# Double-buffered half-swap for the rotary embedding in the heads block, with one DMA semaphore per buffer

A Trainium2 kernel in raw Bass, reviewed for correctness before it was run.

## The reference

~~~python
import jax
import jax.numpy as jnp
from jax import lax
import numpy as np
D_MODEL = 1024
BATCH = 1
SEQ = 1024
DEPTH = 1
HEAD_DIM = 64
N_HEADS = D_MODEL // HEAD_DIM
N_HEADS_SB = N_HEADS // 2
N_HEADS_DIL = N_HEADS - N_HEADS_SB
D_SB = N_HEADS_SB * HEAD_DIM
D_DIL = N_HEADS_DIL * HEAD_DIM
D_IN = 3 * D_SB + 3 * D_DIL
D_FF = 2816
DILATED_PATTERNS = ((128, 1), (512, 4), (2048, 16))
BLOCK = 128
ROPE_THETA = 10000.0
RMS_EPS = 1e-6
HALF_STEP = 0.5
kernel_name = 'hybrid_stickbreak_dilated_macaron'
def rmsnorm(x, gain):
    xf = x.astype(jnp.float32)
    y = xf * lax.rsqrt(jnp.mean(xf * xf, axis=-1, keepdims=True) + RMS_EPS)
    return (y * gain.astype(jnp.float32)).astype(x.dtype)
def swiglu(x, w_gate, w_up, w_down):
    return (jax.nn.silu(x @ w_gate) * (x @ w_up)) @ w_down
def rotary(t, positions):
    half = t.shape[-1] // 2
    inv_freq = ROPE_THETA ** (-jnp.arange(half, dtype=jnp.float32) / half)
    ang = positions.astype(jnp.float32)[:, None] * inv_freq[None, :]
    cos, sin = jnp.cos(ang), jnp.sin(ang)
    tf = t.astype(jnp.float32)
    t1, t2 = tf[..., :half], tf[..., half:]
    return jnp.concatenate([t1 * cos - t2 * sin, t2 * cos + t1 * sin], axis=-1).astype(t.dtype)
def split_heads(t, n_heads):
    b, s, _ = t.shape
    return t.reshape(b, s, n_heads, HEAD_DIM).transpose(0, 2, 1, 3)
def merge_heads(t):
    b, h, s, d = t.shape
    return t.transpose(0, 2, 1, 3).reshape(b, s, h * d)
def stick_breaking_attention(q, k, v):
    b, h, s, d = q.shape
    nb = s // BLOCK
    scale = d ** -0.5
    qb = q.reshape(b, h, nb, BLOCK, d).transpose(2, 0, 1, 3, 4)
    key_pos = jnp.arange(s)
    def one_block(args):
        q_blk, blk = args
        q_pos = blk * BLOCK + jnp.arange(BLOCK)
        z = jnp.einsum('bhqd,bhkd->bhqk', q_blk, k, preferred_element_type=jnp.float32) * scale
        mask = key_pos[None, :] < q_pos[:, None]
        log_beta = jax.nn.log_sigmoid(z)
        log_stay = jnp.where(mask, jax.nn.log_sigmoid(-z), 0.0)
        later = lax.cumsum(log_stay, axis=3, reverse=True) - log_stay
        weights = jnp.where(mask, jnp.exp(log_beta + later), 0.0)
        return jnp.einsum('bhqk,bhkd->bhqd', weights.astype(v.dtype), v)
    out = lax.map(one_block, (qb, jnp.arange(nb)))
    return out.transpose(1, 2, 0, 3, 4).reshape(b, h, s, d)
def _dilated_pattern(q, k, v, window, dilation):
    b, h, s, d = q.shape
    span = window // dilation
    n_comp = s // dilation
    nb = n_comp // BLOCK
    def to_blocks(t):
        t = t.reshape(b, h, n_comp, dilation, d).transpose(0, 1, 3, 2, 4)
        return t.reshape(b, h, dilation, nb, BLOCK, d)
    def with_previous(t):
        prev = jnp.pad(t, ((0, 0), (0, 0), (0, 0), (1, 0), (0, 0), (0, 0)))[:, :, :, :-1]
        return jnp.concatenate([prev, t], axis=4)
    qb = to_blocks(q)
    kb = with_previous(to_blocks(k))
    vb = with_previous(to_blocks(v))
    z = jnp.einsum('bhcnqd,bhcnkd->bhcnqk', qb, kb, preferred_element_type=jnp.float32) * (d ** -0.5)
    q_idx = jnp.arange(BLOCK)[:, None] + BLOCK
    k_idx = jnp.arange(2 * BLOCK)[None, :]
    dist = q_idx - k_idx
    band = (dist >= 0) & (dist <= span)
    has_prev = (jnp.arange(nb) > 0)[:, None, None] | (k_idx >= BLOCK)[None]
    valid = band[None] & has_prev
    z = jnp.where(valid, z, -jnp.inf)
    m = jnp.max(z, axis=-1, keepdims=True)
    p = jnp.exp(z - m)
    denom = jnp.sum(p, axis=-1, keepdims=True)
    o = jnp.einsum('bhcnqk,bhcnkd->bhcnqd', p, vb.astype(jnp.float32)) / denom
    lse = m + jnp.log(denom)
    def from_blocks(t):
        e = t.shape[-1]
        t = t.reshape(b, h, dilation, n_comp, e).transpose(0, 1, 3, 2, 4)
        return t.reshape(b, h, s, e)
    return from_blocks(o), from_blocks(lse)
def dilated_mixture_attention(q, k, v):
    s = q.shape[2]
    outs, lses = [], []
    for window, dilation in DILATED_PATTERNS:
        unit = BLOCK * dilation
        s_pad = -(-s // unit) * unit
        pad = ((0, 0), (0, 0), (0, s_pad - s), (0, 0))
        o, lse = _dilated_pattern(jnp.pad(q, pad), jnp.pad(k, pad), jnp.pad(v, pad), window, dilation)
        outs.append(o[:, :, :s])
        lses.append(lse[:, :, :s])
    alpha = jax.nn.softmax(jnp.stack(lses), axis=0)
    return jnp.sum(alpha * jnp.stack(outs), axis=0).astype(q.dtype)
def token_mixer(h, w_in, sb_out_norm, dil_out_norm, w_out):
    seq = h.shape[1]
    proj = h @ w_in
    cuts = [D_SB, 2 * D_SB, 3 * D_SB, 3 * D_SB + D_DIL, 3 * D_SB + 2 * D_DIL]
    q_sb, k_sb, v_sb, q_dl, k_dl, v_dl = jnp.split(proj, cuts, axis=-1)
    positions = jnp.arange(seq)
    o_sb = stick_breaking_attention(split_heads(q_sb, N_HEADS_SB), split_heads(k_sb, N_HEADS_SB),
                                    split_heads(v_sb, N_HEADS_SB))
    o_dl = dilated_mixture_attention(rotary(split_heads(q_dl, N_HEADS_DIL), positions),
                                     rotary(split_heads(k_dl, N_HEADS_DIL), positions),
                                     split_heads(v_dl, N_HEADS_DIL))
    merged = jnp.concatenate([rmsnorm(merge_heads(o_sb), sb_out_norm),
                              rmsnorm(merge_heads(o_dl), dil_out_norm)], axis=-1)
    return merged @ w_out
def setup_inputs(seed: int = 0) -> dict:
    key = jax.random.key(seed)
    ks = jax.random.split(key, 16)
    def normal(k, shape, scale):
        return jax.random.normal(k, shape, jnp.float32) * scale
    def gain(k, shape):
        return 1.0 + 0.02 * jax.random.normal(k, shape, jnp.float32)
    dm, df = D_MODEL ** -0.5, D_FF ** -0.5
    return {
        'x': normal(ks[0], (BATCH, SEQ, D_MODEL), 1.0),
        'ffn1_norm': gain(ks[1], (DEPTH, D_MODEL)),
        'ffn1_w_gate': normal(ks[2], (DEPTH, D_MODEL, D_FF), dm),
        'ffn1_w_up': normal(ks[3], (DEPTH, D_MODEL, D_FF), dm),
        'ffn1_w_down': normal(ks[4], (DEPTH, D_FF, D_MODEL), df),
        'mix_norm': gain(ks[5], (DEPTH, D_MODEL)),
        'w_in': normal(ks[6], (DEPTH, D_MODEL, D_IN), dm),
        'sb_out_norm': gain(ks[7], (DEPTH, D_SB)),
        'dil_out_norm': gain(ks[8], (DEPTH, D_DIL)),
        'w_out': normal(ks[9], (DEPTH, D_MODEL, D_MODEL), dm),
        'ffn2_norm': gain(ks[10], (DEPTH, D_MODEL)),
        'ffn2_w_gate': normal(ks[11], (DEPTH, D_MODEL, D_FF), dm),
        'ffn2_w_up': normal(ks[12], (DEPTH, D_MODEL, D_FF), dm),
        'ffn2_w_down': normal(ks[13], (DEPTH, D_FF, D_MODEL), df),
        'final_norm': gain(ks[14], (D_MODEL,)),
    }
def reference(x, ffn1_norm, ffn1_w_gate, ffn1_w_up, ffn1_w_down, mix_norm, w_in, sb_out_norm,
              dil_out_norm, w_out, ffn2_norm, ffn2_w_gate, ffn2_w_up, ffn2_w_down, final_norm):
    for layer in range(DEPTH):
        x = x + HALF_STEP * swiglu(rmsnorm(x, ffn1_norm[layer]), ffn1_w_gate[layer],
                                   ffn1_w_up[layer], ffn1_w_down[layer])
        x = x + token_mixer(rmsnorm(x, mix_norm[layer]), w_in[layer], sb_out_norm[layer],
                            dil_out_norm[layer], w_out[layer])
        x = x + HALF_STEP * swiglu(rmsnorm(x, ffn2_norm[layer]), ffn2_w_gate[layer],
                                   ffn2_w_up[layer], ffn2_w_down[layer])
    return rmsnorm(x, final_norm)
_drawn_inputs = setup_inputs
def setup_inputs(seed=0):
    import zlib
    import numpy as np
    out = dict(_drawn_inputs(seed))
    spreads = {}
    factors = {'ffn1_norm': 5.052,
     'sb_out_norm': 5.703,
     'dil_out_norm': 5.956,
     'ffn2_norm': 8.0,
     'final_norm': 2.873}
    for name, (base, spread) in spreads.items():
        noise = np.random.default_rng([zlib.crc32(name.encode()), seed]).standard_normal(out[name].shape)
        drawn = base * np.exp(spread * noise) if base else spread * noise
        out[name] = jnp.asarray(drawn.astype(out[name].dtype))
    for name, factor in factors.items():
        out[name] = (out[name] * factor).astype(out[name].dtype)
    return out
~~~

## The kernel before

This version passed the check below.

Parts that the change does not touch are left out, as marked.

~~~python
from contextlib import ExitStack
import numpy as np
import concourse.bass as bass
from concourse import mybir
F32 = mybir.dt.float32
F32R = mybir.dt.float32r
ALU = mybir.AluOpType
ACT = mybir.ActivationFunctionType
P = 128
SEQ = 1024
D = 1024
DFF = 2816
HEAD = 64
HALF = 512
TT = SEQ // P
KT = D // P
CH = 2
PAIRS = 4
GROUP = D // 2
EPS = 1e-6
SCALE = HEAD ** -0.5
NEG = -1e30
class Norm:
# ... lines 24 to 70 left out
    def lo_part(self, dve, r, bank):
        half, f = r // 2, 4 * (r % 2)
        for j in range(4):
            cols = slice(half * HALF, (half + 1) * HALF)
            dve.wait_ge(self.hi, 4 * r + j + 1)
            dve.scalar_tensor_tensor(out=self.xn_lo[:, f + j, cols], in0=self.b.ps[:, bank + j, :],
                                     scalar=self.gain[:, f + j:f + j + 1],
                                     in1=self.xn_hi[:, f + j, cols].bitcast(F32),
                                     op0=ALU.mult, op1=ALU.subtract).then_inc(self.lo, 1)
def address(eng, value):
    return value if isinstance(value, int) else eng.snap(value)
NP = DFF // (2 * P)
A11, A12, S1, S2, S3, A22, S4 = range(7)
KINDS = 7
PRODUCTS_A = 2 * KINDS
PRODUCTS_ALL = PRODUCTS_A * NP
RING = 8
BANK_OF = (0, 2, 4, 0, 0, 0, 4)
OPENS = (True, True, True, False, False, False, False)
SUM_AT = {S1: 0, S3: 2, S2: 4, S4: 6}
# ... lines 91 to 93 left out
DOWN = ((H11, "w00", 0, True, (0, 0)), (H21, "w10", 4, True, (0, 0)), (HS2, T2_AT, 0, False, (0, 1)),
        (HS1, T1_AT, 4, True, (1, 1)), (HS3, T3_AT, 0, False, (1, 1)), (HS4, "w11", 4, False, (0, 1)),
        (H22, T4_AT, 0, False, (1, 0)))
STEPS_B = len(DOWN) * NP
SLOTS_B = 6
AHEAD = 6
def ffn_block(nc, b, sem, tag, weights, norm, next_norm, t, scratch, x_src, store, load_x=False, next_weights=None,
              final_gain=None):
    with ExitStack() as ctx:
# ... lines 103 to 157 left out
        TURNS_X = ((0, 0, 0), (0, 4, 4), (1, 4, 4), (1, 0, 4))
        @block.sync
        def _(sp):
# ... lines 161 to 178 left out
            def load_op(m):
# ... lines 180 to 193 left out
                else:
                    sp.wait_ge(down_moved, 32 * NP)
                    src = t_dram[c, :, w[0], w[1], :]
                sp.dma_start(b_raw(m)[:, HALF:D], src).then_inc(op_loaded[i], 16)
            if load_x:
                for r in range(4):
                    sp.dma_start(rows[:, r, :], x_src[r * P:(r + 1) * P, :]).then_inc(row_loaded[r], 16)
                    if r == 0:
                        for dst, src in b.constants:
                            sp.dma_start(dst, src).then_inc(b.constants_loaded, 16)
                load_columns(0, 0)
                load_columns(1, 0)
# ... lines 206 to 259 left out
        def _(pool):
# ... lines 261 to 277 left out
            def h_sums(c):
                h = h_buf[c % 2]
                pool.wait_ge(h_done, 4 * (c + 1))
                if c >= 2:
                    pool.wait_ge(h_stored[1][c % 2], 16 * (c // 2))
                pool.tensor_tensor(h[:, HS1, :], h[:, H12, :], h[:, H22, :], ALU.add).then_inc(h_sum, 1)
                pool.wait_ge(h_sum, 4 * c + 1)
                pool.tensor_tensor(h[:, HS3, :], h[:, H12, :], h[:, H11, :], ALU.subtract).then_inc(h_sum, 1)
# ... lines 286 to 306 left out
        def _(act):
# ... lines 308 to 351 left out
            def operand_hi(kind):
# ... lines 353 to 357 left out
                if kind in (2, 3, 4, 5):
                    act.wait_ge(x_sum, {2: 4, 3: 9, 4: 8, 5: 10}[kind])
                act.activation(x_hi[kind], x_raw[src], ACT.Copy).then_inc(x_hi_done, 1)
            def raw_rows(r, at, f):
                for j in range(4):
# ... lines 363 to 418 left out
        def _(dve):
            def weight_lo(n):
                kind, mt = n % PRODUCTS_A // 2, n % 2
                dve.wait_ge(w_hi_done, n + 1)
                dve.tensor_tensor(ring(False, n % RING), a_raw(kind, mt), ring(True, n % RING).bitcast(F32),
                                  ALU.subtract).then_inc(w_split, 1)
            def add(c, p, at, bank):
                mt = p % 2
                dve.wait_ge(product, PRODUCTS_A * c + p + 1)
                dve.tensor_tensor(keep[:, at[mt], :], b.ps[:, bank + mt, :], keep[:, at[mt], :], ALU.add
                                  ).then_inc(added, 1)
            def gated(c, out, at, n_silu, n_added):
                dve.wait_ge(silu_done, 4 * c + n_silu)
                dve.wait_ge(added, 6 * c + n_added)
                dve.tensor_tensor(h_buf[c % 2][:, out, :], keep[:, at[1], :], keep[:, at[0], :], ALU.mult
                                  ).then_inc(h_done, 1)
            def behind(c, p):
                if p in (2, 3):
                    dve.wait_ge(copied, 6 * c + p - 1)
                    add(c, p, copied1, 2)
                if p == (3 if c > 0 else 8):
                    if c >= 2:
# ... lines 441 to 443 left out
                if p in (8, 9):
                    dve.wait_ge(copied, 6 * c + p - 3)
                    add(c, p, copied3, 4)
                if p == 9:
                    gated(c, H22, copied3, 2, 4)
                if p == 11:
                    dve.wait_ge(product, PRODUCTS_A * c + p + 1)
                    dve.wait_ge(silu_done, 4 * c + 3)
                    dve.tensor_tensor(h_buf[c % 2][:, H21, :], b.ps[:, 1, :], keep[:, silu_out, :], ALU.mult
                                      ).then_inc(h_done, 1)
                if p in (12, 13):
                    add(c, p, copied2, 4)
                if p == 13:
                    gated(c, H12, copied2, 4, 6)
# ... lines 458 to 461 left out
            def add_down(i):
                half, cols = DOWN[i][4]
                for j in range(4):
                    r = 4 * half + j
                    dve.wait_ge(step_done, 4 * (NP * (i + 1) - 1) + j + 1)
                    dve.wait_ge(back_loaded, 32)
                    at = rows[:, r, cols * HALF:(cols + 1) * HALF]
                    dve.scalar_tensor_tensor(out=at, in0=b.ps[:, DOWN[i][2] + j, :], scalar=0.5, in1=at,
                                             op0=ALU.mult, op1=ALU.add).then_inc(y_added, 1)
            def operand_lo(kind):
                src = {0: 0, 1: 1, 2: 0, 3: 0, 4: 3, 5: 1, 6: 2}[kind]
                dve.wait_ge(x_hi_done, kind + 1)
                dve.tensor_tensor(x_lo[kind], x_raw[src], x_hi[kind].bitcast(F32), ALU.subtract
                                  ).then_inc(x_split, 1)
            def normed_result(r):
                next_norm.row_reciprocal(dve, r)
                dve.scalar_tensor_tensor(out=rows[:, r, :], in0=rows[:, r, :], scalar=b.rstd[:, r:r + 1],
                                         in1=t.s_raw[:, :, :].rearrange("p a c -> p (a c)"), op0=ALU.mult,
                                         op1=ALU.mult).then_inc(normed, 1)
            def finished(r):
                if final_gain is not None:
# ... lines 483 to 493 left out
            for j in range(4):
                dve.wait_ge(norm.turned, 4 + j + 1)
                dve.tensor_scalar(x_raw[1][:, j, :], b.ps[:, 4 + j, :], norm.gain[:, 4 + j:5 + j], None, ALU.mult
                                  ).then_inc(raw_copied21, 1)
            operand_lo(0)
# ... lines 499 to 505 left out
            for j in range(4):
                dve.wait_ge(norm.turned, 12 + j + 1)
                dve.scalar_tensor_tensor(out=x_raw[0][:, j, :], in0=b.ps[:, 4 + j, :],
                                         scalar=norm.gain[:, j:j + 1], in1=x_raw[0][:, j, :], op0=ALU.mult,
                                         op1=ALU.subtract).then_inc(x_sum, 1)
            dve.wait_ge(raw_copied, 8)
            for j in range(4):
                dve.scalar_tensor_tensor(out=x_raw[3][:, j, :], in0=b.ps[:, 4 + j, :],
                                         scalar=norm.gain[:, j:j + 1], in1=x_raw[2][:, j, :], op0=ALU.mult,
                                         op1=ALU.subtract).then_inc(x_sum, 1)
            weight_lo(4)
# ... lines 517 to 629 left out
STEPS = 8
SB_KIND, DIL_KIND = 0, 1
HALVES = 6
Q, K, V = 0, 1, 2
PRODUCTS = ((Q, 0), (K, 0), (Q, 1), (K, 1), (V, 0), (V, 1))
ROTATED = 4
ROTATE_BEHIND = 1
UNITS = ((3, 2), (3, 2), (3, 3, 2), (3, 3, 2), (3, 3, 2, 0), (3, 3, 2, 0), (2, 2, 1, 0, 0), (0, 0, 1, 0, 0))
ENDS = {next(s for s in range(STEPS) if sum(map(sum, UNITS[:s + 1])) >= KT * (j + 1)): j for j in range(HALVES)}
# ... lines 639 to 644 left out
def bank_count(s):
    return sum(banks_of(u) for u in range(s))
BANKS = bank_count(STEPS)
TURNS = BANKS + 2
def turn_index(s, j, v_turn):
    return 1 + bank_count(s) + j + (v_turn and s == STEPS - 1)
def wt_slot(s, j):
    return (bank_count(s) + j) % 4
def banks_back(it, kind, s, j, n):
    while j < n:
        n -= j + 1
        s -= 1
        if s < 0:
            if isinstance(it, int) and it == 0 and kind == 0:
                return None
            it, kind, s = (it, 0, STEPS - 1) if kind == 1 else (it - 1, 1, STEPS - 1)
        j = banks_of(s) - 1
    return it, kind, s, j - n
def values_done(it, kind, s, j):
    bank = banks_back(it, kind, s, j, 2)
    return bank[:3] if bank and bank[3] == banks_of(bank[2]) - 1 else None
def v_turned_in(it, kind, s, project):
    if s == 0:
        return it, kind, 1
    if s == STEPS - 1 and project:
        return it + (kind + 1) // 2, (kind + 1) % 2, 0
    return None
def units_between(s, j):
    start = sum(map(sum, UNITS[:s])) + sum(UNITS[s][:j])
    return start, start + UNITS[s][j]
def heads_block(nc, b, sem, norm, w_in, mask, log_count, cos, sin, o_dram, w_out, group_gain):
    with ExitStack() as ctx:
        def sb(name, shape, dt=F32):
            return ctx.enter_context(nc.sbuf_tensor(f"heads_{name}", shape, dt))
        cos_sb, sin_sb = sb("cos", [P, SEQ]), sb("sin", [P, SEQ])
        log_count_sb = sb("log_count", [P, SEQ])
        mask_f = sb("mask_f", [P, 4, P])
        wt = sb("wt", [P, 4, 4, 2, P], F32R)
        o_stage = sb("o_stage", [HEAD, 2, SEQ])
        w_raw, w_hi, w_lo = [b.w_raw[:, i, :, :] for i in range(2)], b.w_hi, b.w_lo
        qk_hi = [[sb(f"{n}_hi{kind}", [P, SEQ], F32R) for n in "qk"] for kind in range(2)]
        qk_lo = [[sb(f"{n}_lo{kind}", [P, SEQ], F32R) for n in "qk"] for kind in range(2)]
        v_both = [sb(f"v_both{kind}", [P, TT, 2, P], F32R) for kind in range(2)]
        o_low = sb("o_low", [HEAD, 2, P])
        v_turned = sb("v_feature_major", [P, HALF])
        weight = [[b.scaled[:, 2 * s + a, :] for a in range(2)] for s in range(2)]
        stay = [[sb(f"stay{s}{a}", [P, SEQ + 1]) for a in range(2)] for s in range(2)]
        qk_raw = [sb(f"qk_raw{i}", [P, HALF]) for i in range(2)]
        rot_swap, rot_out = sb("rot_swap", [P, HALF]), sb("rot_out", [P, HALF])
        mask_r = sb("mask_r", [P, 4, P], F32R)
        row_max, neg_max, row_sum, row_inv = (sb(n, [P, 4]) for n in ("row_max", "neg_max", "row_sum", "row_inv"))
        tables_loaded = sem("tables_loaded")
        tables_ready = sem("tables_ready")
        w_loaded = [sem(f"w_loaded{i}") for i in range(2)]
        w_hi_done, w_split = sem("w_hi_done"), sem("w_split")
        proj_ready, proj_free = sem("proj_ready"), sem("proj_free")
        sb_hi_done, sb_split = sem("sb_qk_hi_done"), sem("sb_qk_split")
        rot_swapped, rot_cos, rot_sin, rot_sum = (sem(f"rot_{n}") for n in ("swapped", "cos", "sin", "sum"))
        rot_hi_done, rot_split = sem("rot_hi_done"), sem("rot_split")
        z_ready = sem("z_ready")
        gates_ready, products_ready, sb_weights = sem("gates_ready"), sem("products_ready"), sem("sb_weights")
        dil_max, dil_negmax, dil_exp, dil_inv, dil_weights = (
            sem(f"dil_{n}") for n in ("max", "negmax", "exp", "inv", "weights"))
        scores_seen = sem("dil_scores_seen")
        turned, turn_hi_done, turn_split = sem("turned"), sem("turn_hi_done"), sem("turn_split")
        out_w_loaded = [sem(f"out_w_loaded{i}") for i in range(2)]
        out_w_hi_done, out_w_gained, out_w_split = (sem(f"out_w_{n}") for n in ("hi_done", "gained", "split"))
        pv_ready, o_low_done, o_low_sum, o_copied = (
            sem("pv_ready"), sem("o_low_done"), sem("o_low_sum"), sem("o_copied"))
        o_stored = [sem(f"o_stored{h}") for h in range(2)]
        block = ctx.enter_context(nc.Block())
        BANK_PV, BANK_TURN, BANK_PROJ = 4, 5, 7
        z_banks = [b.ps[:, 2 * a:2 * a + 2, :].rearrange("p a c -> p (a c)") for a in range(2)]
        values = b.ps[:, BANK_PV, :].rearrange("p (a n c) -> p a n c", a=2, n=2)
        def n_keys(s):
            return P * (s + 1)
        def z_first(s):
            return P if s == 4 else 0
        def z_of(s, a):
            return z_banks[a][:, z_first(s):z_first(s) + n_keys(s)]
        def first_bank(j):
            return (BANK_PV, BANK_PROJ)[j % 2]
        def pair_of(it, kind, ahead):
            k = kind + ahead
            return it + k // 2, k % 2
        def run(it, kind):
            return 2 * it + kind
        @block.sync
        def _(sp):
            def load_weights(it, kind, piece):
                n = 3 * kind + piece
                slot = n % 2
                first = address(sp, (6 * it + n) * P)
                sp.wait_ge(w_split, 2 + 6 * it + n - 1)
                sp.dma_start(w_raw[slot][:, :, :], w_in[bass.ds(first, P), :].rearrange(
                    "p (k c) -> p k c", k=KT)).then_inc(w_loaded[slot], 16)
            def load_out_weights(f):
                sp.dma_start(b.w_raw[:, f % 2, :, :], w_out[f * P:(f + 1) * P, :].rearrange(
                    "p (k c) -> p k c", k=KT)).then_inc(out_w_loaded[f % 2], 16)
            def swap_halves(it, kind, j):
                sp.wait_ge(proj_free, 1 + HALVES * run(it, kind) + j + 1)
                sp.wait_ge(rot_split, 1 + ROTATED * it + j)
                for head in range(2):
                    for part in range(2):
                        src = head * HEAD + part * 32
                        dst = head * HEAD + (1 - part) * 32
                        sp.dma_start(rot_swap[dst:dst + 32, :], qk_raw[j % 2][src:src + 32, :]
                                     ).then_inc(rot_swapped, 16)
            def store_part(it, kind, part):
                cols = slice(part * HALF, (part + 1) * HALF)
                sp.wait_ge(o_copied, 1 + STEPS * run(it, kind) + 4 * part + 4)
                for head in range(2):
                    first = address(sp, kind * GROUP + it * P + head * HEAD)
                    sp.dma_start(o_dram[bass.ds(first, HEAD), cols], o_stage[:, head, cols]
                                 ).then_inc(o_stored[part], 16)
            def one_run(it, kind, project=True, more=True):
                it1, kind1 = pair_of(it, kind, 1)
                it2, kind2 = pair_of(it, kind, 2)
                if project:
                    load_weights(it1, kind1, V)
                if kind1 == DIL_KIND:
                    swap_halves(it1, kind1, 0)
                    swap_halves(it1, kind1, 1)
                if more:
                    load_weights(it2, kind2, Q)
                if kind1 == DIL_KIND:
                    swap_halves(it1, kind1, 2)
                    swap_halves(it1, kind1, 3)
                if not project:
                    for f in range(2, KT):
                        sp.wait_ge(out_w_split, f - 1)
                        load_out_weights(f)
                store_part(it, kind, 0)
                if more:
                    load_weights(it2, kind2, K)
                elif project:
                    sp.wait_ge(w_split, 2 + 6 * PAIRS)
                    load_out_weights(0)
                    load_out_weights(1)
                store_part(it, kind, 1)
            sp.sem_inc(w_split, 4)
            sp.sem_inc(w_hi_done, 2)
            sp.sem_inc(w_loaded[0], 16)
            sp.sem_inc(w_loaded[1], 16)
            load_weights(0, 0, V)
            sp.wait_ge(b.x_stored, 16 * TT)
            for dst, src in ((mask_f[:, :, :], mask), (log_count_sb[:, :], log_count), (cos_sb[:, :], cos),
                             (sin_sb[:, :], sin)):
                sp.dma_start(dst, src).then_inc(tables_loaded, 16)
            load_weights(0, 1, Q)
            load_weights(0, 1, K)
            sp.sem_inc(o_stored[0], 32)
            sp.sem_inc(o_stored[1], 32)
# ... lines 798 to 805 left out
        def _(pool):
            def products(it, s):
                for a in range(2):
                    nk = n_keys(s)
                    beta = weight[s % 2][a][:, SEQ - nk:SEQ]
                    pool.wait_ge(products_ready, 2 * STEPS * it + 2 * s + a + 1)
                    pool.tensor_tensor(beta, beta, stay[s % 2][a][:, SEQ - nk + 1:SEQ + 1], ALU.mult
                                       ).then_inc(sb_weights, 1)
            def split_weights(it, kind, piece):
# ... lines 815 to 819 left out
            def rotate_cos(it, j):
                half = PRODUCTS[j][1]
                n = ROTATED * it + j
                pool.wait_ge(proj_free, 1 + HALVES * run(it, DIL_KIND) + j + 1)
                pool.wait_ge(rot_split, 1 + n)
                pool.tensor_tensor(rot_out[:, :], qk_raw[j % 2][:, :], cos_sb[:, half * HALF:(half + 1) * HALF],
                                   ALU.mult).then_inc(rot_cos, 1)
            def projected_lo(it, j):
                piece, half = PRODUCTS[j]
                cols = slice(half * HALF, (half + 1) * HALF)
                pool.wait_ge(sb_hi_done, ROTATED * it + j + 1)
                pool.tensor_tensor(qk_lo[SB_KIND][piece][:, cols], qk_raw[j % 2][:, :],
                                   qk_hi[SB_KIND][piece][:, cols].bitcast(F32), ALU.subtract).then_inc(sb_split, 1)
            def step(it, kind, s, project=True, last=False):
                it1, kind1 = pair_of(it, kind, 1)
# ... lines 835 to 837 left out
                elif not last and kind1 == SB_KIND:
                    products(it1, 0)
                if project and ENDS.get(s, HALVES) < ROTATED:
                    if kind1 == DIL_KIND:
                        rotate_cos(it1, ENDS[s])
# ... lines 843 to 850 left out
            def split_out_weights(f):
                raw = b.w_raw[:, f % 2, :, :].rearrange("p k c -> p (k c)")
                pool.wait_ge(out_w_hi_done, f + 1)
                pool.tensor_tensor(raw, raw, group_gain[:, f:f + 1].to_broadcast([P, D]), ALU.mult
                                   ).then_inc(out_w_gained, 1)
                pool.wait_ge(out_w_gained, f + 1)
# ... lines 857 to 863 left out
            for j in range(HALVES):
                if j < ROTATED:
                    projected_lo(0, j)
                if j == 2:
# ... lines 868 to 878 left out
        def _(act):
# ... lines 880 to 922 left out
            def projected(it, kind, j, bank=BANK_PROJ):
                piece, half = PRODUCTS[j]
                cols = slice(half * HALF, (half + 1) * HALF)
                act.wait_ge(proj_ready, 1 + HALVES * run(it, kind) + j + 1)
                if piece == V:
                    act.activation(v_turned[:, :], b.ps[:, bank, :], ACT.Copy).then_inc(proj_free, 1)
                else:
                    if kind == DIL_KIND:
                        act.wait_ge(rot_split, 1 + ROTATED * it + j - (j > 0))
                    if kind == SB_KIND and (j > 1 or not (isinstance(it, int) and it == 0)):
                        act.wait_ge(sb_split, ROTATED * it + j - (j > 0))
                    act.activation(qk_raw[j % 2][:, :], b.ps[:, bank, :], ACT.Copy).then_inc(proj_free, 1)
                if piece != V and kind == SB_KIND:
                    act.wait_ge(proj_free, 1 + HALVES * run(it, kind) + j + 1)
                    act.activation(qk_hi[kind][piece][:, cols], qk_raw[j % 2][:, :], ACT.Copy).then_inc(sb_hi_done, 1)
            def split_out_weights(f):
                if f == 0:
# ... lines 940 to 943 left out
            def rotated_hi(it, j):
                piece, half = PRODUCTS[j]
                act.wait_ge(rot_sum, ROTATED * it + j + 1)
                act.activation(qk_hi[DIL_KIND][piece][:, half * HALF:(half + 1) * HALF], rot_out[:, :],
                               ACT.Copy).then_inc(rot_hi_done, 1)
            def values_low(it, kind, s):
# ... lines 950 to 952 left out
            def step(it, kind, s, project=True, last=False):
# ... lines 954 to 962 left out
                for j in range(banks_of(s)):
# ... lines 964 to 970 left out
                    if ahead and j == (0 if leads else min(1, banks_of(s) - 1)):
                        elementwise(nit, nkind, ns, 1)
                if project and kind1 == DIL_KIND and ENDS.get(s - 1, HALVES) < ROTATED:
                    rotated_hi(it1, ENDS[s - 1])
                if project and ends_before(s, banks_of(s)):
# ... lines 976 to 1010 left out
        def _(dve):
            def scan(it, s, a):
                nk = n_keys(s)
                dve.wait_ge(gates_ready, 2 * STEPS * it + 2 * s + a + 1)
                back = stay[s % 2][a][:, SEQ - nk:SEQ][:, ::-1]
                dve.tensor_tensor_scan(back, back, back, 1.0, ALU.mult, ALU.min).then_inc(products_ready, 1)
            def masked_max(it, s, a):
                nk = n_keys(s)
# ... lines 1019 to 1024 left out
                dve.tensor_tensor_reduce(weight[s % 2][a][:, keys], z_of(s, a), log_count_sb[:, keys], 1.0,
                                         -3e38, ALU.add, ALU.max, row_max[:, c:c + 1]).then_inc(dil_max, 1)
                dve.wait_ge(dil_max, 2 * STEPS * it + 2 * s + a + 1)
                dve.tensor_scalar(neg_max[:, c:c + 1], row_max[:, c:c + 1], -SCALE, None, ALU.mult
                                  ).then_inc(dil_negmax, 1)
            def normalize(it, s, a):
                nk = n_keys(s)
                keys = slice(SEQ - nk, SEQ)
                c = 2 * (s % 2) + a
                n = 2 * STEPS * it + 2 * s + a + 1
                dve.wait_ge(dil_exp, n)
                dve.reciprocal(row_inv[:, c:c + 1], row_sum[:, c:c + 1]).then_inc(dil_inv, 1)
                dve.wait_ge(dil_inv, n)
                dve.tensor_scalar(weight[s % 2][a][:, keys], weight[s % 2][a][:, keys], row_inv[:, c:c + 1], None,
                                  ALU.mult).then_inc(dil_weights, 1)
            def elementwise(it, kind, s, a):
                if kind == SB_KIND:
                    scan(it, s, a)
                else:
                    masked_max(it, s, a)
            def weights_lo(it, kind, s, j, v_turn):
                n = 1 + TURNS * run(it, kind) + turn_index(s, j, v_turn)
                bank = BANK_TURN + turn_index(s, j, v_turn) % 2
                dve.wait_ge(turn_hi_done, n + 1)
                tiles = len(turned_tiles(s, j))
                dve.tensor_tensor(wt[:, wt_slot(s, j), 0:tiles, 1, :],
                                  b.ps[:, bank, 0:tiles * P].rearrange("p (t c) -> p t c", c=P),
                                  wt[:, wt_slot(s, j), 0:tiles, 0, :].bitcast(F32), ALU.subtract
                                  ).then_inc(turn_split, 1)
            def v_lo_part(it, kind, half, n, bank):
                dve.wait_ge(turn_hi_done, n + 1)
                part = slice(4 * half, 4 * half + 4)
                dve.tensor_tensor(v_both[kind][:, part, :, HEAD:P],
                                  b.ps[:, bank, :].rearrange("p (t h c) -> p t h c", h=2, c=HEAD),
                                  v_both[kind][:, part, :, 0:HEAD].bitcast(F32), ALU.subtract
                                  ).then_inc(turn_split, 1)
            def values_out(it, kind, s):
                if s % 4 == 0:
                    dve.wait_ge(o_stored[s // 4], 32 * (run(it, kind) + 1))
                n = STEPS * run(it, kind) + s + 1
                dve.wait_ge(o_low_done, n)
                dve.tensor_tensor(o_low[:, :, :], values[0:HEAD, :, 1, :], o_low[:, :, :], ALU.add
                                  ).then_inc(o_low_sum, 1)
                dve.wait_ge(o_low_sum, n)
                dve.tensor_tensor(o_stage[:, :, s * P:(s + 1) * P], values[0:HEAD, :, 0, :], o_low[:, :, :], ALU.add
                                  ).then_inc(o_copied, 1)
            def rotate(it, j):
                half = PRODUCTS[j][1]
                cols = slice(half * HALF, (half + 1) * HALF)
                n = ROTATED * it + j
                dve.wait_ge(rot_swapped, 64 * (n + 1))
                dve.tensor_tensor(rot_swap[:, :], rot_swap[:, :], sin_sb[:, cols], ALU.mult).then_inc(rot_sin, 1)
                dve.wait_ge(rot_sin, n + 1)
                dve.wait_ge(rot_cos, n + 1)
                dve.tensor_tensor(rot_out[:, :], rot_out[:, :], rot_swap[:, :], ALU.add).then_inc(rot_sum, 1)
            def rotated_lo(it, j):
                piece, half = PRODUCTS[j]
                cols = slice(half * HALF, (half + 1) * HALF)
                dve.wait_ge(rot_hi_done, ROTATED * it + j + 1)
                dve.tensor_tensor(qk_lo[DIL_KIND][piece][:, cols], rot_out[:, :],
                                  qk_hi[DIL_KIND][piece][:, cols].bitcast(F32), ALU.subtract
                                  ).then_inc(rot_split, 1)
            def step(it, kind, s, project=True, last=False):
                it1, kind1 = pair_of(it, kind, 1)
                nit, nkind, ns = (it, kind, s + 1) if s < STEPS - 1 else (it1, kind1, 0)
                ahead = not (last and s == STEPS - 1)
                rot = None
                if project and kind1 == DIL_KIND and ENDS.get(s - 1, HALVES) < ROTATED:
                    rot = (it1, ENDS[s - 1])
                leads = nkind == DIL_KIND
                if ahead and leads:
                    elementwise(nit, nkind, ns, 0)
                if v_turned_in(it, kind, s, project):
                    i = turn_index(s, -1, True)
                    v_lo_part(*v_turned_in(it, kind, s, project), 1 + TURNS * run(it, kind) + i, BANK_TURN + i % 2)
                for j in range(banks_of(s)):
                    weights_lo(it, kind, s, j, project)
                    if values_done(it, kind, s, j):
                        values_out(*values_done(it, kind, s, j))
                    if ahead and not leads and j == 0:
                        elementwise(nit, nkind, ns, 0)
                    if ahead and j == (0 if leads else min(1, banks_of(s) - 1)):
                        elementwise(nit, nkind, ns, 1)
                    if j == min(ROTATE_BEHIND, banks_of(s) - 1) and rot:
                        rotate(*rot)
                if ahead and nkind == DIL_KIND:
                    normalize(nit, ns, 0)
                    normalize(nit, ns, 1)
                if rot:
                    rotated_lo(*rot)
                if last and s == STEPS - 1:
                    values_out(it, kind, s)
            def one_run(it, kind, first=0, end=STEPS, project=True, last=False):
                for s in range(first, end):
                    step(it, kind, s, project, last)
            norm.lo_part(dve, 2, 0)
            for j in range(HALVES):
                if j == 0:
                    norm.lo_part(dve, 3, 0)
                if j == 4:
# ... lines 1125 to 1141 left out
        def _(pe):
            def project(it, kind, u0, u1, bank=BANK_PROJ, ahead=0):
                for u in range(u0, u1):
# ... lines 1145 to 1147 left out
                    hi, lo = w_hi[n % 2], w_lo[n % 2]
                    cols = slice(half * HALF, (half + 1) * HALF)
                    out = b.ps[:, bank, :]
                    if k == 0:
                        pe.wait_ge(w_split, 2 + 6 * it + n + 1)
                        if not (ahead and j == 0):
                            pe.wait_ge(proj_free, 1 + HALVES * run(it, kind) + j - ahead)
                    pe.matmul(out, hi[:, k, :], norm.xn_hi[:, k, cols], start=(k == 0), stop=False)
                    pe.matmul(out, hi[:, k, :], norm.xn_lo[:, k, cols], start=False, stop=False)
                    last = pe.matmul(out, lo[:, k, :], norm.xn_hi[:, k, cols], start=False, stop=(k == KT - 1))
                    if k == KT - 1:
                        last.then_inc(proj_ready, 1)
            def scores(it, kind, s):
                (q_hi, k_hi), (q_lo, k_lo) = qk_hi[kind], qk_lo[kind]
                if s in (0, 4):
                    if kind == SB_KIND:
                        pe.wait_ge(sb_split, ROTATED * it + (2 if s == 0 else 4))
                    else:
                        pe.wait_ge(rot_split, 1 + ROTATED * it + (2 if s == 0 else 4))
                if s > 0 or kind == DIL_KIND:
                    before = (it, kind, s - 1) if s > 0 else (it, SB_KIND, STEPS - 1)
# ... lines 1169 to 1204 left out
            def turn_v(it, kind, half, bank, before):
                pe.wait_ge(proj_free, 1 + HALVES * run(it, kind) + ROTATED + half + 1)
                if before is not None:
                    pe.wait_ge(turn_split, before)
# ... lines 1209 to 1249 left out
            pe.sem_inc(o_copied, 1)
            pe.sem_inc(rot_split, 1)
            pe.sem_inc(z_ready, 1)
            norm.turn(pe, 2, 0)
            for j in range(HALVES):
# ... lines 1255 to 1257 left out
                if j == 0:
                    norm.turn(pe, 3, 0, 12)
                if j == ROTATED:
                    turn_v(0, 0, 0, BANK_TURN + 1, None)
            pe.wait_ge(tables_ready, 1)
# ... lines 1263 to 1279 left out
OQ = 256
def output_block(nc, b, sem, w_split_buffers, o_split_buffers, o_dram, x_dram):
    with ExitStack() as ctx:
        def sb(name, shape, dt=F32):
            return ctx.enter_context(nc.sbuf_tensor(f"out_{name}", shape, dt))
# ... lines 1285 to 1296 left out
        QUARTERS = SEQ // OQ
        BANK_SUM = (7, 4, 5, 6)
        SUMS_BEHIND = {1: 0, 3: 1, 9: 2, 15: 3}
        def features(group):
            return slice(group * (KT // 2), (group + 1) * (KT // 2))
        COLS = 2 * OQ // P
# ... lines 1303 to 1328 left out
        def _(pool):
            for n in range(2 * QUARTERS):
                first = n % 2 * (KT // 2)
                pool.wait_ge(o_squared, n + 1)
                pool.tensor_tensor(o_sq[:, first:first + 2, :], o_sq[:, first:first + 2, :],
                                   o_sq[:, first + 2:first + 4, :], ALU.add).then_inc(o_halved, 1)
                pool.wait_ge(o_halved, n + 1)
                pool.tensor_tensor(o_sq[:, first, :], o_sq[:, first, :], o_sq[:, first + 1, :], ALU.add
                                   ).then_inc(o_folded, 1)
        @block.scalar
# ... lines 1339 to 1364 left out
        def _(dve):
# ... lines 1366 to 1373 left out
            def reciprocals(q):
                cols = slice(q * COLS, (q + 1) * COLS)
                dve.wait_ge(root_done, q + 1)
                dve.reciprocal(rstd[:, cols], root[:, cols]).then_inc(rstd_done, 1)
            dve.memset(ones[:, :], 1.0).then_inc(ones_set, 1)
            quarter(0)
            reciprocals(0)
            quarter(1)
            for t in range(TT):
# ... lines 1383 to 1391 left out
                for half in range(2):
                    cols = slice(half * HALF, (half + 1) * HALF)
                    for group in range(2):
                        m = 4 * t + 2 * half + group
# ... lines 1396 to 1460 left out
def build(nc, a, out):
    x_dram = nc.dram_tensor("x_between", [SEQ, D], F32, kind="Internal").ap()
    o_dram = nc.dram_tensor("o_between", [D, SEQ], F32, kind="Internal").ap()
    with ExitStack() as ctx:
        def sem(name):
            return ctx.enter_context(nc.semaphore(name))
        def sb(name, shape, dt=F32):
            return ctx.enter_context(nc.sbuf_tensor(name, shape, dt))
        b = Buffers()
        b.ps = ctx.enter_context(nc.psum_tensor("banks", [P, 8, HALF], F32))
# ... lines 1471 to 1485 left out
        scratch = (nc.dram_tensor("h_operands", [NP, P, 7, HALF], F32, kind="Internal").ap(),
                   nc.dram_tensor("down_operands", [NP, P, 2, 2, HALF], F32, kind="Internal").ap())
        with ExitStack() as first:
            t = FfnTiles(lambda name, shape, dt=F32: first.enter_context(nc.sbuf_tensor(f"ffn1_{name}", shape, dt)))
# ... lines 1490 to 1493 left out
        with nc.sbuf_tensor("x_second", [P, TT * D], F32) as work:
            b.x = work[:, :].rearrange("p (t d) -> p t d", d=D)
            with (nc.sbuf_tensor("out_o_hi", [P, KT, SEQ], F32R) as o_hi,
                  nc.sbuf_tensor("out_o_lo", [P, KT, SEQ], F32R) as o_lo):
                output_block(nc, b, sem, b.first_pair, (o_hi, o_lo), o_dram, x_dram)
            with ExitStack() as second:
                t = FfnTiles(lambda name, shape, dt=F32: second.enter_context(
                    nc.sbuf_tensor(f"ffn2_{name}", shape, dt)), work)
                ffn_block(nc, b, sem, "ffn2", (a["ffn2_w_gate"], a["ffn2_w_up"], a["ffn2_w_down"]), ffn2_norm,
                          final_norm, t, scratch, x_dram, out, final_gain=a["final_norm"])
def kernel(**inputs):
# ... lines 1505 to 1528 left out
    a = {k[3:]: nc.dram_tensor(k, v.shape, F32, kind="ExternalInput").ap() for k, v in arrays.items()}
    out = nc.dram_tensor("out_dram", [SEQ, D], F32, kind="ExternalOutput").ap()
# ... lines 1531 to 1534 left out
~~~

## The change

The rotary step needs a copy of each projected half-tile with its 32-row halves exchanged, and SBUF-to-SBUF DMAs make that copy. The change gives the copy two buffers, `rot_swap[0]` and `rot_swap[1]`, chosen by `j % 2` as `qk_raw` already is. The swap for half j can then be issued as soon as its projection has been evacuated, without waiting for rotation j-1. Each buffer has its own completion semaphore, and the vector engine waits on the one that belongs to its half.

~~~diff
--- before.py
+++ after.py
@@ -689,18 +689,19 @@
         v_turned = sb("v_feature_major", [P, HALF])
         weight = [[b.scaled[:, 2 * s + a, :] for a in range(2)] for s in range(2)]
         stay = [[sb(f"stay{s}{a}", [P, SEQ + 1]) for a in range(2)] for s in range(2)]
         qk_raw = [sb(f"qk_raw{i}", [P, HALF]) for i in range(2)]
-        rot_swap, rot_out = sb("rot_swap", [P, HALF]), sb("rot_out", [P, HALF])
+        rot_swap, rot_out = [sb(f"rot_swap{i}", [P, HALF]) for i in range(2)], sb("rot_out", [P, HALF])
         mask_r = sb("mask_r", [P, 4, P], F32R)
         row_max, neg_max, row_sum, row_inv = (sb(n, [P, 4]) for n in ("row_max", "neg_max", "row_sum", "row_inv"))
         tables_loaded = sem("tables_loaded")
         tables_ready = sem("tables_ready")
         w_loaded = [sem(f"w_loaded{i}") for i in range(2)]
         w_hi_done, w_split = sem("w_hi_done"), sem("w_split")
         proj_ready, proj_free = sem("proj_ready"), sem("proj_free")
         sb_hi_done, sb_split = sem("sb_qk_hi_done"), sem("sb_qk_split")
-        rot_swapped, rot_cos, rot_sin, rot_sum = (sem(f"rot_{n}") for n in ("swapped", "cos", "sin", "sum"))
+        rot_swapped = [sem(f"rot_swapped{i}") for i in range(2)]
+        rot_cos, rot_sin, rot_sum = (sem(f"rot_{n}") for n in ("cos", "sin", "sum"))
         rot_hi_done, rot_split = sem("rot_hi_done"), sem("rot_split")
         z_ready = sem("z_ready")
         gates_ready, products_ready, sb_weights = sem("gates_ready"), sem("products_ready"), sem("sb_weights")
         dil_max, dil_negmax, dil_exp, dil_inv, dil_weights = (
@@ -742,15 +743,14 @@
                 sp.dma_start(b.w_raw[:, f % 2, :, :], w_out[f * P:(f + 1) * P, :].rearrange(
                     "p (k c) -> p k c", k=KT)).then_inc(out_w_loaded[f % 2], 16)
             def swap_halves(it, kind, j):
                 sp.wait_ge(proj_free, 1 + HALVES * run(it, kind) + j + 1)
-                sp.wait_ge(rot_split, 1 + ROTATED * it + j)
                 for head in range(2):
                     for part in range(2):
                         src = head * HEAD + part * 32
                         dst = head * HEAD + (1 - part) * 32
-                        sp.dma_start(rot_swap[dst:dst + 32, :], qk_raw[j % 2][src:src + 32, :]
-                                     ).then_inc(rot_swapped, 16)
+                        sp.dma_start(rot_swap[j % 2][dst:dst + 32, :], qk_raw[j % 2][src:src + 32, :]
+                                     ).then_inc(rot_swapped[j % 2], 16)
             def store_part(it, kind, part):
                 cols = slice(part * HALF, (part + 1) * HALF)
                 sp.wait_ge(o_copied, 1 + STEPS * run(it, kind) + 4 * part + 4)
                 for head in range(2):
@@ -1071,13 +1071,13 @@
             def rotate(it, j):
                 half = PRODUCTS[j][1]
                 cols = slice(half * HALF, (half + 1) * HALF)
                 n = ROTATED * it + j
-                dve.wait_ge(rot_swapped, 64 * (n + 1))
-                dve.tensor_tensor(rot_swap[:, :], rot_swap[:, :], sin_sb[:, cols], ALU.mult).then_inc(rot_sin, 1)
+                dve.wait_ge(rot_swapped[j % 2], 64 * (ROTATED // 2 * it + j // 2 + 1))
+                dve.tensor_tensor(rot_swap[j % 2][:, :], rot_swap[j % 2][:, :], sin_sb[:, cols], ALU.mult).then_inc(rot_sin, 1)
                 dve.wait_ge(rot_sin, n + 1)
                 dve.wait_ge(rot_cos, n + 1)
-                dve.tensor_tensor(rot_out[:, :], rot_out[:, :], rot_swap[:, :], ALU.add).then_inc(rot_sum, 1)
+                dve.tensor_tensor(rot_out[:, :], rot_out[:, :], rot_swap[j % 2][:, :], ALU.add).then_inc(rot_sum, 1)
             def rotated_lo(it, j):
                 piece, half = PRODUCTS[j]
                 cols = slice(half * HALF, (half + 1) * HALF)
                 dve.wait_ge(rot_hi_done, ROTATED * it + j + 1)
~~~

## The check

The check is the build for the chip, then a run in the instruction-level simulator with its race detector on. The run must end, and the outputs must be finite and agree with the reference within bounds. The ways it can end:

A. it passes
B. a data race: two accesses to the same memory (SBUF, PSUM or DRAM) that nothing orders, a PSUM bank conflict among them
C. a semaphore race: a wait that different increments can meet, or an increment or clear that is not ordered with a wait and can change what the wait sees
D. deadlock or hang: instructions wait on each other for ever, whether the build finds the cycle, the simulator stops, or the run times out
E. NaN or inf turns up in an output or on the way
F. wrong values: finite, but they differ from the reference by more than the check allows
G. a read of memory that was never written or still holds another tile's data, or an access out of bounds
H. the build refuses the kernel: no space, an operand or instruction that the hardware rules do not allow, or a check of the builder such as low-precision accumulation
I. the chip stops the program with an error

## The review, before the run

**Reuse of `rot_swap[j % 2]` (highest risk).** `swap_halves` lost `sp.wait_ge(rot_split, 1 + ROTATED * it + j)`. The DMA must still follow the last DVE access to the same buffer, which is rotation j-2, or half j+2 of the previous trip when j is 0 or 1.

The remaining wait is `proj_free >= 1 + HALVES * run + j + 1`. ACT makes that increment on the activation that writes `qk_raw[j % 2]`. Before that activation ACT runs `act.wait_ge(rot_split, 1 + ROTATED * it + j - (j > 0))`. By half:
- j=0 and j=1 need `rot_split >= 1+4*it`, so all four rotations of trip it-1 are finished.
- j=2 needs 2+4*it, so `rotated_lo(0)` is finished.
- j=3 needs 3+4*it, so `rotated_lo(1)` is finished.

`rotated_lo(j)` waits for `rot_hi_done`, which follows `rot_sum`, which is signalled by the last read of `rot_swap[j % 2]`. The chain DVE → ACT → SP therefore orders the reuse at distance two. At distance one the buffers differ.

**Reuse of `qk_raw`.** ACT overwrites `qk_raw[0]` for j=2 only after `rotated_lo(0)`. That follows `rotate(0)`, which waited for all four swap DMAs and for `rot_cos`. The next stick-breaking projection follows `rotated_hi` of half 3 in ACT program order. From `UNITS`, halves 0 to 3 end in steps 1 to 4, so their rotations fall in steps 2 to 5 of the same run. This is unchanged.

**Semaphore counts.** Four DMAs of 16 give 64 per half. Each parity sees two halves per trip, so 128. The wait `64 * (ROTATED // 2 * it + j // 2 + 1)` gives 128*it+64 for j=0 and 1, and 128*it+128 for j=2 and 3. At it=3 the last value is 512, equal to the increments issued.

**Two swaps in flight.** Halves 0 and 1 can now be in flight together. On one shared semaphore their partial completions could mix, the danger the Trainium skill's DMA page describes for in-flight DMAs that share a semaphore. They are on separate semaphores. The next DMAs on the same semaphore are issued only after DVE has passed the previous wait.

**`rot_out` stays single.** `rotate_cos` still waits for `rot_split >= 1 + n`, so the previous `rotated_lo` has read it. Safe.

**In-place multiply.** `rot_sin` is waited for before the add reads the buffer. Both instructions use `j % 2`. Safe.

**Other SP work.** The SP stream now runs earlier. `load_weights` has its own `w_split` wait, `store_part` waits for `o_copied`, and the output weight loads wait for `w_split` or `out_w_split`. None relied on the removed wait. Removing a wait adds no cycle.

**Cross-block reuse.** The first swap stands after `sp.wait_ge(b.x_stored, 16 * TT)` in SP order. Only `rot_out`, `mask_r` and the small statistics move by 2 KiB, and none is used before `tables_loaded` is complete.

**Initialisation and numerics.** Four 32-row copies cover all 128 rows and 512 columns before DVE reads. The arithmetic is identical.

**SBUF space (least trust).** The new buffer costs 2 KiB per partition. Heads tensors before the change come to about 115.25 KiB. The implied live shared buffers are `xn_hi` and `xn_lo` at 64, the raw and split weights at 24, and `scaled` at 16, giving about 219.25 KiB.

The old version fitted, so the usual 208 KiB after DMA scratch cannot be the limit here. Against the 224 KiB the skill's SBUF page gives, about 2.75 KiB remains after the change for the identity, gains and statistics. That is plausible but tight, and the allocation code is not shown.

**Semaphore budget.** One more is needed. The heads block goes from 40 to 41, and nothing visible suggests that the semaphores run out.

Chances: A 82%, B 4%, C 2%, D 1%, E 0.5%, F 1%, G 1%, H 8%, I 0.5%.

Forecast: A.

## The result

The version passed the check. It also gave the right result on a Trainium2 chip.

## An earlier try

An earlier version of this change failed with a semaphore race:

~~~text
SemaphoreRace: DVE (I-8024) waits for semaphore $169 rot_swapped >= 64, which can be met by SP (I-6457) (incremented it to 16), SP (I-6458) (incremented it to 32), SP (I-6459) (incremented it to 48), SP (I-6460) (incremented it to 64) and also by SP (I-6460) (incremented it to 64), SP (I-6464) (incremented it to 80), SP (I-6465) (incremented it to 96), SP (I-6466) (incremented it to 112): on hardware the wait may pass after either.
~~~

From that version to this one:

~~~diff
--- before.py
+++ after.py
@@ -693,19 +693,20 @@
         rot_swap, rot_out = [sb(f"rot_swap{i}", [P, HALF]) for i in range(2)], sb("rot_out", [P, HALF])
         mask_r = sb("mask_r", [P, 4, P], F32R)
         row_max, neg_max, row_sum, row_inv = (sb(n, [P, 4]) for n in ("row_max", "neg_max", "row_sum", "row_inv"))
         tables_loaded = sem("tables_loaded")
         tables_ready = sem("tables_ready")
         w_loaded = [sem(f"w_loaded{i}") for i in range(2)]
         w_hi_done, w_split = sem("w_hi_done"), sem("w_split")
         proj_ready, proj_free = sem("proj_ready"), sem("proj_free")
         sb_hi_done, sb_split = sem("sb_qk_hi_done"), sem("sb_qk_split")
-        rot_swapped, rot_cos, rot_sin, rot_sum = (sem(f"rot_{n}") for n in ("swapped", "cos", "sin", "sum"))
+        rot_swapped = [sem(f"rot_swapped{i}") for i in range(2)]
+        rot_cos, rot_sin, rot_sum = (sem(f"rot_{n}") for n in ("cos", "sin", "sum"))
         rot_hi_done, rot_split = sem("rot_hi_done"), sem("rot_split")
         z_ready = sem("z_ready")
         gates_ready, products_ready, sb_weights = sem("gates_ready"), sem("products_ready"), sem("sb_weights")
         dil_max, dil_negmax, dil_exp, dil_inv, dil_weights = (
             sem(f"dil_{n}") for n in ("max", "negmax", "exp", "inv", "weights"))
         scores_seen = sem("dil_scores_seen")
         turned, turn_hi_done, turn_split = sem("turned"), sem("turn_hi_done"), sem("turn_split")
         out_w_loaded = [sem(f"out_w_loaded{i}") for i in range(2)]
         out_w_hi_done, out_w_gained, out_w_split = (sem(f"out_w_{n}") for n in ("hi_done", "gained", "split"))
@@ -742,19 +743,19 @@
                 sp.dma_start(b.w_raw[:, f % 2, :, :], w_out[f * P:(f + 1) * P, :].rearrange(
                     "p (k c) -> p k c", k=KT)).then_inc(out_w_loaded[f % 2], 16)
             def swap_halves(it, kind, j):
                 sp.wait_ge(proj_free, 1 + HALVES * run(it, kind) + j + 1)
                 for head in range(2):
                     for part in range(2):
                         src = head * HEAD + part * 32
                         dst = head * HEAD + (1 - part) * 32
                         sp.dma_start(rot_swap[j % 2][dst:dst + 32, :], qk_raw[j % 2][src:src + 32, :]
-                                     ).then_inc(rot_swapped, 16)
+                                     ).then_inc(rot_swapped[j % 2], 16)
             def store_part(it, kind, part):
                 cols = slice(part * HALF, (part + 1) * HALF)
                 sp.wait_ge(o_copied, 1 + STEPS * run(it, kind) + 4 * part + 4)
                 for head in range(2):
                     first = address(sp, kind * GROUP + it * P + head * HEAD)
                     sp.dma_start(o_dram[bass.ds(first, HEAD), cols], o_stage[:, head, cols]
                                  ).then_inc(o_stored[part], 16)
             def one_run(it, kind, project=True, more=True):
                 it1, kind1 = pair_of(it, kind, 1)
@@ -1065,19 +1066,19 @@
                 dve.tensor_tensor(o_low[:, :, :], values[0:HEAD, :, 1, :], o_low[:, :, :], ALU.add
                                   ).then_inc(o_low_sum, 1)
                 dve.wait_ge(o_low_sum, n)
                 dve.tensor_tensor(o_stage[:, :, s * P:(s + 1) * P], values[0:HEAD, :, 0, :], o_low[:, :, :], ALU.add
                                   ).then_inc(o_copied, 1)
             def rotate(it, j):
                 half = PRODUCTS[j][1]
                 cols = slice(half * HALF, (half + 1) * HALF)
                 n = ROTATED * it + j
-                dve.wait_ge(rot_swapped, 64 * (n + 1))
+                dve.wait_ge(rot_swapped[j % 2], 64 * (ROTATED // 2 * it + j // 2 + 1))
                 dve.tensor_tensor(rot_swap[j % 2][:, :], rot_swap[j % 2][:, :], sin_sb[:, cols], ALU.mult).then_inc(rot_sin, 1)
                 dve.wait_ge(rot_sin, n + 1)
                 dve.wait_ge(rot_cos, n + 1)
                 dve.tensor_tensor(rot_out[:, :], rot_out[:, :], rot_swap[j % 2][:, :], ALU.add).then_inc(rot_sum, 1)
             def rotated_lo(it, j):
                 piece, half = PRODUCTS[j]
                 cols = slice(half * HALF, (half + 1) * HALF)
                 dve.wait_ge(rot_hi_done, ROTATED * it + j + 1)
                 dve.tensor_tensor(qk_lo[DIL_KIND][piece][:, cols], rot_out[:, :],
~~~

## Why

**What the removed wait did.** Before the change, swap j waited for `rot_split` at `1 + ROTATED * it + j`. That ordered three things: reuse of the single `rot_swap`, reuse of the count on the single `rot_swapped`, and swap j behind rotation j-1. The new version has to supply the first two by other means, because the third is now gone on purpose.

**The completion semaphore.** This is the place the evidence decides. The earlier try already had two buffers and no `rot_split` wait in `swap_halves`, but kept one `rot_swapped`. It failed with a semaphore race on a wait for 64. In `64 * (n + 1)` that value means n = 0, so it = 0 and j = 0.

The tool names four increments of 16 that meet the wait, from I-6457 to I-6460. It names another four that also meet it: I-6460, I-6464, I-6465 and I-6466. The values 80 to 112 belong to the fifth to seventh copies, which are part of the swap of half 1. Half 0's wait could therefore pass on its own last copy and three of half 1's while its first three were still moving.

Halves 0 and 1 can overlap because ACT's guard `act.wait_ge(rot_split, 1 + ROTATED * it + j - (j > 0))` asks for the same value, 1 + 4·it, for both.

In the passing version they count on different semaphores. The next copies on `rot_swapped[0]` are those of half 2. SP issues them after `proj_free`, which ACT raises only after `rot_split` reaches 2 + 4·it. That increment is `rotated_lo(0)`, which DVE runs after `rotate(0)` and so after its wait on `rot_swapped[0]`. The same chain at 3 + 4·it covers half 3 on `rot_swapped[1]`. In the next trip, halves 0 and 1 need 5 + 4·it, which means all four rotations are finished. When a wait is tested, no later increment on its semaphore can be pending.

**The counts.** Each half adds 4 × 16 = 64, and each semaphore serves two halves per trip, so 128. The wait `64 * (ROTATED // 2 * it + j // 2 + 1)` gives 128·it + 64 for halves 0 and 1, and 128·it + 128 for halves 2 and 3. Keeping `64 * (n + 1)` on the split semaphores would ask for 128 at half 1, which its own four copies do not supply. DVE would be waiting on copies of half 3 that stand behind its own progress (not run).

**The buffer.** A swap into `rot_swap[j % 2]` must follow the last read by rotation j-2, the `rot_out` add. The same DVE → ACT → SP chain does this. Nothing orders swap 1 behind rotation 0, so removing the wait while keeping one buffer would let SP overwrite `rot_swap` under DVE (not run).

**The source and `rot_out`.** ACT refills `qk_raw[0]` for half 2 only after `rotated_lo(0)`. By then `rotate(0)` has waited for all four copies out of `qk_raw[0]` and for `rot_cos`. `rot_out` is still single, and Pool still waits for `rot_split` at `1 + n` before writing it.

**What is not settled.** The second buffer adds 2 KiB per partition and the split adds one semaphore. The pass shows that both fit, but the allocations of the shared buffers are left out, so the margin is unknown. No timing is shown, so the gain from the earlier issue is unknown too.

## On a chip

This version also gave the right result on a Trainium2 chip. In general, one clean run on a chip does not try every order in which DMA engines finish: the Trainium skill's page "DMA: Bandwidth & Descriptors" says that two in-flight DMAs sharing a semaphore can let a wait pass early, and the earlier try's tool message says the same of its wait "on hardware". Whether that earlier try would have given wrong values on a chip was not run.

## The review in hindsight

The forecast was right. The deciding step was the list of ACT guard values for each half, followed by "The chain DVE → ACT → SP therefore orders the reuse at distance two." It replaced the removed wait with an order found in code the diff does not touch.

The paragraph on two swaps in flight went further: "On one shared semaphore their partial completions could mix". The earlier try shows exactly that failure, and the review had named the split semaphores as the cure before seeing it.

The weakest part is the SBUF tally. "The old version fitted, so the usual 208 KiB after DMA scratch cannot be the limit here" rests on sizes inferred for shared buffers whose allocations are not shown. If any of them overlap, the sum is too high and the conclusion may fall with it. The build settles only that the extra 2 KiB fits, not the 2.75 KiB margin.

## What to carry to other kernels

When a second buffer lets two DMA transfers be in flight, give each buffer its own completion semaphore. On a shared one, increments of the later transfer can meet the earlier transfer's wait, as the race report here shows. Then recompute the wait values per semaphore, and look for the chain that keeps the next transfer on the same semaphore behind the consumer's previous wait, and the next write of the same buffer behind its last read. When a wait is deleted, list everything it ordered and find the line that now orders each item.
